# Finer chunks and an earlier issue schedule for reloading the spilled FFN activations in the down projection

A Trainium2 kernel in raw Bass, reviewed for correctness before it was run.

## The reference

~~~python
import math
import jax, jax.numpy as jnp
from jax import lax
import numpy as np
D_MODEL = 1024
BATCH = 1
SEQ = 1024
DEPTH = 1
N_MEM = 256
D_FF = 2816
D_POOL = 512
POOL_WINDOWS = (2, 4, 8, 16)
N_POOL_GROUPS = len(POOL_WINDOWS)
POOL_GROUP = D_POOL // N_POOL_GROUPS
D_SSM = 256
SSM_GROUP = 16
N_SSM_GROUPS = D_SSM // SSM_GROUP
SSM_STATE = 64
N_XHEADS = 4
XHEAD_DIM = D_MODEL // N_XHEADS
D_IN = D_POOL + D_SSM + 2 * D_MODEL
EPS = 1e-6
kernel_name = "hybrid_pool_s5_gated_encoder_layer"
def _rms_norm(v, g):
    vf = v.astype(jnp.float32)
    r = lax.rsqrt(jnp.mean(vf * vf, axis=-1, keepdims=True) + EPS)
    return (vf * r).astype(v.dtype) * g
def _swiglu(u, w_gate, w_up, w_down):
    return (jax.nn.silu(u @ w_gate) * (u @ w_up)) @ w_down
def _centred_pool_minus_self(v, window):
    L = v.shape[1]
    left = window // 2
    right = window - 1 - left
    c = jnp.concatenate([jnp.zeros_like(v[:, :1]), jnp.cumsum(v, axis=1)], axis=1)
    t = jnp.arange(L)
    lo = jnp.clip(t - left, 0, L)
    hi = jnp.clip(t + right + 1, 0, L)
    s = jnp.take(c, hi, axis=1) - jnp.take(c, lo, axis=1)
    cnt = (hi - lo).astype(jnp.float32)[None, :, None]
    return s / cnt - v
def _pool_mixer(p, pool_w, pool_scale):
    B_, L, _ = p.shape
    pf = p.astype(jnp.float32)
    groups = [
        _centred_pool_minus_self(pf[..., g * POOL_GROUP:(g + 1) * POOL_GROUP], w)
        for g, w in enumerate(POOL_WINDOWS)
    ]
    pooled = jnp.stack(groups, axis=2).astype(p.dtype)
    mixed = jnp.einsum('blgc,gcd->blgd', pooled, pool_w)
    return mixed.reshape(B_, L, D_POOL) * pool_scale
def _complex_linear_combine(e1, e2):
    a1r, a1i, b1r, b1i = e1
    a2r, a2i, b2r, b2i = e2
    ar = a2r * a1r - a2i * a1i
    ai = a2r * a1i + a2i * a1r
    br = a2r * b1r - a2i * b1i + b2r
    bi = a2r * b1i + a2i * b1r + b2i
    return (ar, ai, br, bi)
def _s5_bidirectional(s, a_re, a_im, log_dt, b_re, b_im, c_re, c_im, d_skip):
    B_, L, _ = s.shape
    uf = s.astype(jnp.float32).reshape(B_, L, N_SSM_GROUPS, SSM_GROUP)
    y = uf * d_skip.astype(jnp.float32).reshape(N_SSM_GROUPS, SSM_GROUP)
    for direction in range(2):
        ar = a_re[direction].astype(jnp.float32)
        ai = a_im[direction].astype(jnp.float32)
        dt = jnp.exp(log_dt[direction].astype(jnp.float32))[:, None]
        mag = jnp.exp(dt * ar)
        ang = dt * ai
        abr = mag * jnp.cos(ang)
        abi = mag * jnp.sin(ang)
        den = ar * ar + ai * ai
        nr = abr - 1.0
        qr = (nr * ar + abi * ai) / den
        qi = (abi * ar - nr * ai) / den
        br = b_re[direction].astype(jnp.float32)
        bi = b_im[direction].astype(jnp.float32)
        bbr = qr[..., None] * br - qi[..., None] * bi
        bbi = qr[..., None] * bi + qi[..., None] * br
        bur = jnp.einsum('gph,blgh->blgp', bbr, uf)
        bui = jnp.einsum('gph,blgh->blgp', bbi, uf)
        a_r = jnp.broadcast_to(abr, bur.shape)
        a_i = jnp.broadcast_to(abi, bur.shape)
        _, _, xr, xi = lax.associative_scan(
            _complex_linear_combine, (a_r, a_i, bur, bui), axis=1, reverse=(direction == 1))
        cr = c_re[direction].astype(jnp.float32)
        ci = c_im[direction].astype(jnp.float32)
        y = y + jnp.einsum('ghp,blgp->blgh', cr, xr) - jnp.einsum('ghp,blgp->blgh', ci, xi)
    return y.reshape(B_, L, D_SSM).astype(s.dtype)
def _cross_attention(u, mem_n, w_q, w_kv, w_xo):
    B_, L, _ = u.shape
    M = mem_n.shape[1]
    q = (u @ w_q).reshape(B_, L, N_XHEADS, XHEAD_DIM)
    kv = mem_n @ w_kv
    k = kv[..., :D_MODEL].reshape(B_, M, N_XHEADS, XHEAD_DIM)
    v = kv[..., D_MODEL:].reshape(B_, M, N_XHEADS, XHEAD_DIM)
    scores = jnp.einsum('blhd,bmhd->bhlm', q.astype(jnp.float32), k.astype(jnp.float32)) / math.sqrt(XHEAD_DIM)
    probs = jax.nn.softmax(scores, axis=-1).astype(u.dtype)
    o = jnp.einsum('bhlm,bmhd->blhd', probs, v).reshape(B_, L, D_MODEL)
    return o @ w_xo
def setup_inputs(seed: int = 0) -> dict:
    key = jax.random.key(seed)
    ks = iter(jax.random.split(key, 48))
    f32 = jnp.float32
    def nrm(shape, scale):
        return jax.random.normal(next(ks), shape, f32) * scale
    def gain(shape):
        return 1.0 + 0.02 * jax.random.normal(next(ks), shape, f32)
    L_ = DEPTH
    G, P, H = N_SSM_GROUPS, SSM_STATE, SSM_GROUP
    inp = {}
    inp['x'] = jax.random.normal(next(ks), (BATCH, SEQ, D_MODEL), f32)
    inp['mem'] = jax.random.normal(next(ks), (BATCH, N_MEM, D_MODEL), f32)
    inp['ffn1_norm'] = gain((L_, D_MODEL))
    inp['ffn1_w_gate'] = nrm((L_, D_MODEL, D_FF), D_MODEL ** -0.5)
    inp['ffn1_w_up'] = nrm((L_, D_MODEL, D_FF), D_MODEL ** -0.5)
    inp['ffn1_w_down'] = nrm((L_, D_FF, D_MODEL), D_FF ** -0.5)
    inp['mix_norm'] = gain((L_, D_MODEL))
    inp['w_in'] = nrm((L_, D_MODEL, D_IN), D_MODEL ** -0.5)
    inp['pool_w'] = nrm((L_, N_POOL_GROUPS, POOL_GROUP, POOL_GROUP), POOL_GROUP ** -0.5)
    inp['pool_scale'] = gain((L_, D_POOL))
    inp['w_pool_proj'] = nrm((L_, D_POOL, D_MODEL), D_POOL ** -0.5)
    a_re = -0.5 + 0.01 * jax.random.normal(next(ks), (L_, 2, G, P), f32)
    a_im = math.pi * jnp.arange(P, dtype=f32) + 0.01 * jax.random.normal(next(ks), (L_, 2, G, P), f32)
    inp['ssm_a_re'] = a_re
    inp['ssm_a_im'] = a_im
    inp['ssm_log_dt'] = jax.random.uniform(next(ks), (L_, 2, G), f32, math.log(1e-3), math.log(1e-1))
    inp['ssm_b_re'] = nrm((L_, 2, G, P, H), (2.0 * H) ** -0.5)
    inp['ssm_b_im'] = nrm((L_, 2, G, P, H), (2.0 * H) ** -0.5)
    inp['ssm_c_re'] = nrm((L_, 2, G, H, P), (2.0 * P) ** -0.5)
    inp['ssm_c_im'] = nrm((L_, 2, G, H, P), (2.0 * P) ** -0.5)
    inp['ssm_d'] = nrm((L_, D_SSM), 1.0)
    inp['w_glu_val'] = nrm((L_, D_SSM, D_MODEL), D_SSM ** -0.5)
    inp['w_glu_gate'] = nrm((L_, D_SSM, D_MODEL), D_SSM ** -0.5)
    inp['w_mix_out'] = nrm((L_, D_MODEL, D_MODEL), D_MODEL ** -0.5)
    inp['xattn_norm'] = gain((L_, D_MODEL))
    inp['mem_norm'] = gain((L_, D_MODEL))
    inp['w_q'] = nrm((L_, D_MODEL, D_MODEL), D_MODEL ** -0.5)
    inp['w_kv'] = nrm((L_, D_MODEL, 2 * D_MODEL), D_MODEL ** -0.5)
    inp['w_xo'] = nrm((L_, D_MODEL, D_MODEL), D_MODEL ** -0.5)
    inp['ffn2_norm'] = gain((L_, D_MODEL))
    inp['ffn2_w_gate'] = nrm((L_, D_MODEL, D_FF), D_MODEL ** -0.5)
    inp['ffn2_w_up'] = nrm((L_, D_MODEL, D_FF), D_MODEL ** -0.5)
    inp['ffn2_w_down'] = nrm((L_, D_FF, D_MODEL), D_FF ** -0.5)
    inp['final_norm'] = gain((D_MODEL,))
    return inp
def reference(x, mem, ffn1_norm, ffn1_w_gate, ffn1_w_up, ffn1_w_down,
              mix_norm, w_in, pool_w, pool_scale, w_pool_proj,
              ssm_a_re, ssm_a_im, ssm_log_dt, ssm_b_re, ssm_b_im, ssm_c_re, ssm_c_im, ssm_d,
              w_glu_val, w_glu_gate, w_mix_out,
              xattn_norm, mem_norm, w_q, w_kv, w_xo,
              ffn2_norm, ffn2_w_gate, ffn2_w_up, ffn2_w_down, final_norm):
    h = x
    for l in range(DEPTH):
        h = h + 0.5 * _swiglu(_rms_norm(h, ffn1_norm[l]), ffn1_w_gate[l], ffn1_w_up[l], ffn1_w_down[l])
        u = _rms_norm(h, mix_norm[l])
        proj = u @ w_in[l]
        p = proj[..., :D_POOL]
        s = proj[..., D_POOL:D_POOL + D_SSM]
        g_pool = proj[..., D_POOL + D_SSM:D_POOL + D_SSM + D_MODEL]
        g_ssm = proj[..., D_POOL + D_SSM + D_MODEL:]
        z_pool = _pool_mixer(p, pool_w[l], pool_scale[l]) @ w_pool_proj[l]
        y_ssm = jax.nn.gelu(_s5_bidirectional(s, ssm_a_re[l], ssm_a_im[l], ssm_log_dt[l],
                                              ssm_b_re[l], ssm_b_im[l], ssm_c_re[l], ssm_c_im[l], ssm_d[l]))
        z_ssm = (y_ssm @ w_glu_val[l]) * jax.nn.sigmoid(y_ssm @ w_glu_gate[l])
        merged = jax.nn.sigmoid(g_pool) * z_pool + jax.nn.sigmoid(g_ssm) * z_ssm
        h = h + merged @ w_mix_out[l]
        h = h + _cross_attention(_rms_norm(h, xattn_norm[l]), _rms_norm(mem, mem_norm[l]),
                                 w_q[l], w_kv[l], w_xo[l])
        h = h + 0.5 * _swiglu(_rms_norm(h, ffn2_norm[l]), ffn2_w_gate[l], ffn2_w_up[l], ffn2_w_down[l])
    return _rms_norm(h, final_norm)
_drawn_inputs = setup_inputs
def setup_inputs(seed=0):
    import zlib
    import numpy as np
    out = dict(_drawn_inputs(seed))
    spreads = {}
    factors = {'ffn1_norm': 6.446,
     'mix_norm': 5.587,
     'pool_scale': 6.9,
     'ssm_a_re': 64.0,
     'ssm_a_im': 28.928,
     'ssm_log_dt': 29.72,
     'ssm_b_re': 40.832,
     'ssm_b_im': 40.928,
     'ssm_c_re': 40.584,
     'ssm_c_im': 39.968,
     'xattn_norm': 8.0,
     'mem_norm': 8.0,
     'ffn2_norm': 27.736,
     'final_norm': 8.438}
    for name, (base, spread) in spreads.items():
        noise = np.random.default_rng([zlib.crc32(name.encode()), seed]).standard_normal(out[name].shape)
        drawn = base * np.exp(spread * noise) if base else spread * noise
        out[name] = __import__('jax').numpy.asarray(drawn.astype(out[name].dtype))
    for name, factor in factors.items():
        out[name] = (out[name] * factor).astype(out[name].dtype)
    return out
~~~

## The kernel before

This version passed the check below.

Parts that the change does not touch are left out, as marked.

~~~python
import numpy as np
import concourse.bass as bass
from concourse import mybir
from contextlib import ExitStack
F32 = mybir.dt.float32
F32R = mybir.dt.float32r
ALU = mybir.AluOpType
ACT = mybir.ActivationFunctionType
AX = mybir.AxisListType.X
P = 128
D = 1024
L = 1024
KT = D // P
HALF = 512
F_FF = 2816
FT = F_FF // P
N_MEM = 256
HEADS = 4
HD = D // HEADS
WINDOWS = (2, 4, 8, 16)
PAD = max(WINDOWS) // 2
G = 16
HG = 16
S = 64
T = P // HG
NC = L // T
PAIRS = G // 2
COLS = 2 * PAIRS
DIAGS = 2 * T - 1
EPS = 1e-6
RING = 6
KV_BUFFER = (0, 1, 2, 3, 0, 1, 2, 3, 0, 1, 2, 4, 0, 1, 2, 4)
KP, FP, MP = KT // 2, FT // 2, KT // 2
EARLY_GATES = 2
INV_2PI = float(np.float32(1 / (2 * np.pi)))
ROUND = 1.5 * 2.0 ** 23
TWO_PI_HI = 6.28125
TWO_PI_LO = float(np.float32(2 * np.pi - 6.28125))
PI_IN = 3.1415925
GU_ORDER = ("w11", "w12", "s2", "s1", "w22", "s3", "s4")
GU_FIRST = ("s1", "s2", "s3", "w22", "w11", "w12", "s4")
GU_X = {"w11": ("b", 0), "w12": ("b", 1), "s4": ("b", 2), "s1": ("t", 0), "s3": ("t", 1), "w22": ("t", 2), "s2": ("t", 3)}
GU_N = 7 * FT
COPIES_FIRST, ADDS_FIRST, ADDS = 2, 9, 7
TURN_AT = ((4, 0), (4, 2), (4, 4), (4, 6), (6, 0), (6, 2), (6, 4), (6, 6))
KERN_AT = ((10, 4), (10, 5), (14, 4), (14, 5))
TURN_OUT = tuple((n + (i + 2) // 7, (i + 2) % 7) for n, i in TURN_AT)
DN = (((0,), 0, (((0, 1), 1), ((1, 1), 1)), 2),
      ((2, 3, 1), 1, (((1, 0), 1), ((1, 1), -1)), 0),
      ((2, 0, -1), 3, (((1, 1), 1),), 1),
      ((0, 3, 1), 2, (((0, 0), 1), ((1, 1), 1)), 3),
      ((3,), 0, (((0, 0), 1), ((1, 0), 1)), 4),
      ((0, 1, 1), 3, (((0, 0), -1), ((0, 1), 1)), 5),
      ((1, 3, -1), 2, (((0, 0), 1),), 6))
ACT_CHUNKS = ((0, 4), (4, 8), (8, 10))
DN_TARGETS = [sum(len(x[2]) for x in DN[:k]) for k in range(len(DN) + 1)]
DN_N = len(DN) * FP
DN_STEPS, DN_BANKS, DN_EVACS = len(DN) * (FP - 1), len(DN) * MP, DN_TARGETS[-1] * MP
LAST_STEPS, LAST_SUMS, LAST_SPREAD, LAST_ROOT = 4, 1, 3, 73
LAST_ODD, LAST_ODD_ADDS = (58, 59, 60, 62), (63, 64, 66)
LAST_EVEN, LAST_EVEN_ADDS = (67, 68), (71, 72)
ODD_FIRST = (1, 3, 5, 7, 0, 2, 4, 6)
SUMS_AT, SPREAD_AT = (1, 1), (1, 6)
def bank_ring(f):
    uses = []
    for n in range(FT):
        for i in range(7):
            if f == 0:
                uses += [("turn", TURN_AT.index((n, i)))] if (n, i) in TURN_AT else []
                uses += [("kern", KERN_AT.index((n, i)))] if (n, i) in KERN_AT else []
            else:
                uses += [("sums",)] if (n, i) == SUMS_AT else [("spread", 0), ("spread", 1)] if (n, i) == SPREAD_AT else []
            uses.append(("gu", n, i))
    uses += [("dn", s, mp) for s in range(len(DN)) for mp in range(MP)]
    return uses
RING_USES = [bank_ring(f) for f in range(2)]
BANK_AT = [{use: k for k, use in enumerate(uses)} for uses in RING_USES]
class Tally:
    def __init__(self, sem):
        self.sem, self.n = sem, 0
    def add(self, k=1):
        self.n += k
        return self.n
    def at(self, back=0):
        return self.n - back
class Pass:
    def __init__(self, kind, key, halves, raw):
        self.kind, self.key, self.halves, self.raw = kind, key, halves, raw
        self.landed, self.load_after, self.after, self.part = [], 0, [], 0
        self.high = self.sum = 0
        self.low = self.release = None
def stage_units():
    kv = [("v", k) for k in range(KT)] + [("k", m) for m in range(KT)]
    mix = [("w_in", 4), ("w_in", 5)] + [("w_in", m) for m in range(4)] + [("w_in", 6 + m) for m in range(KT)]
    mix += [("pool_proj", j) for j in range(KT // 2)]
    for j in range(KT // 2):
        mix += [("w_in", 14 + 2 * j), ("w_in", 15 + 2 * j), ("glu", j)]
    mix += [("mix_out", m) for m in range(KT)]
    att = [("w_q", m) for m in range(KT)] + [("w_xo", m) for m in range(KT)]
    return kv, mix + att
def weight_plan():
    ops, holder = [], [None] * RING
    landed, last_read = [0] * 8, [[None, None] for _ in range(4)]
    lows = {"pool": 0, "dve": 0}
    at = units = unit_hi = high = sums = 0
    def take(kind, key, count, raw, low_by="pool"):
        nonlocal at
        at += at % count
        op = Pass(kind, key, [(at + k) % RING for k in range(count)], raw)
        at += count
        op.after = [holder[h].release for h in op.halves if holder[h]]
        for h in op.halves:
            holder[h] = op
        lows[low_by] += 1
        op.low = low_by, lows[low_by]
        ops.append(op)
        return op
    def arrive(raw, loads):
        after = sorted({x for r in raw for x in last_read[r] if x})
        for r in raw:
            landed[r] += 16 * loads
        return after, [(r, landed[r]) for r in raw]
    def arrive_part(r, part):
        landed[r + 4 * part] += 16
        return [last_read[r][part]], [(r + 4 * part, landed[r + 4 * part])]
    def unit():
        nonlocal units, unit_hi
        op = take("unit", units, 2, [units % 2])
        op.load_after, op.landed = arrive(op.raw, 1)
        units, unit_hi = units + 1, unit_hi + 1
        op.high, op.release = unit_hi, ("used", units)
        last_read[op.raw[0]] = [op.low, op.low]
    def ffn(f):
        nonlocal high, sums
        for n in range(FT):
            raw = [2 * ((n + 1 - f) % 2), 2 * ((n + 1 - f) % 2) + 1]
            after, where = arrive(raw, 1)
            order = GU_ORDER if n else GU_FIRST
            for i, name in enumerate(order):
                op = take("gu", (f, n, i, name), 1, raw)
# ... lines 141 to 149 left out
        for s, (w, *_) in enumerate(DN):
            for kp in range(FP):
                r = (first + (kp // 2 if s == 0 else (FP + 1) // 2 + (s - 1) * FP + kp)) % 4
                part = kp % 2 if s == 0 else 0
                after, where = arrive_part(r, part) if s == 0 else arrive([r], len(w[:2]))
                op = take("dn", (f, s, kp), 1, [r], "dve" if len(w) > 1 else "pool")
                op.load_after, op.landed, op.part = after, where, part
                high += 1
                op.high = high
                if len(w) > 1:
                    sums += 1
                    op.sum = sums
# ... lines 162 to 173 left out
def build(nc, a):
    ctx = ExitStack()
    with ctx:
        def sem(name):
            return ctx.enter_context(nc.semaphore(name))
        def tensors(where, specs):
            return [where.enter_context(nc.sbuf_tensor(n, s, d)) for n, s, d in specs]
# ... lines 181 to 244 left out
        ps = [ctx.enter_context(nc.psum_tensor(f"ps{i}", [P, 2, HALF], F32)) for i in range(4)]
        def scratch(name, shape, dt=F32):
            return nc.dram_tensor(name, shape, dt).ap()
# ... lines 248 to 251 left out
        d_h = scratch("d_h", (KT, P, L))
        d_act = scratch("d_act", (len(DN), FP, P, HALF))
        s_w_used, s_gstep, s_dstep, s_dbank = (sem(n) for n in ("w_used", "gu_op_done", "dn_step_done", "dn_bank_done"))
        released = {"used": s_w_used, "gstep": s_gstep, "dstep": s_dstep, "dbank": s_dbank}
# ... lines 256 to 291 left out
        s_gcopy, s_gadd, s_gate, s_silu, s_act, s_actst = (sem(n) for n in
            ("gu_bank_copied", "gu_bank_added", "gate_scaled", "silu_written", "act_written", "act_stored"))
        s_acts = [[sem(f"acts_loaded{b}_{c}") for c in range(len(ACT_CHUNKS))] for b in range(4)]
        s_xre, s_a_hi, s_a_lo, s_dev = (sem(n) for n in ("x_reloaded", "act_hi_written", "act_lo_written", "dn_bank_added"))
        s_bgo, s_bhi, s_bsq, s_badd = (sem(n) for n in ("h_tiles_final", "next_hi_written", "h_squared", "h_squares_added"))
# ... lines 297 to 300 left out
        ffn_ops = [[op for op in plan if op.kind != "unit" and op.key[0] == f] for f in range(2)]
        assert all(len(x) == GU_N + DN_N for x in ffn_ops)
        def gu_op(f, n, i):
            return ffn_ops[f][7 * n + i]
# ... lines 305 to 332 left out
        def acts_arrived(f, s, kp):
            if kp == FP - 1:
                return s_act, FP * (f + 1)
            c = [a0 <= kp < a1 for a0, a1 in ACT_CHUNKS].index(True)
            homes = [x[1] for x in DN]
            return s_acts[homes[s]][c], 16 * (f * homes.count(homes[s]) + homes[:s + 1].count(homes[s]))
# ... lines 339 to 348 left out
        NCA = PAIRS * (T + 1) * HG
# ... lines 350 to 360 left out
        NT = PAIRS * NC
        t_c, t_s = tables[:, 6 * L:7 * L], tables[:, 7 * L:8 * L]
        assert NT == L
        PL = {n: start_room[:, at:at + w] for n, at, w in (
            ("ar", 0, COLS), ("ai", COLS, COLS), ("ld", 2 * COLS, COLS))}
        o = 3 * COLS
        NE = COLS * (T + 1)
# ... lines 368 to 377 left out
        N_KEPT = 2 * NE + 2 * COLS * HG
        assert N_KEPT <= L
        KEPT_AT, KV_ROOM = 5 * L, 2 * L
# ... lines 381 to 405 left out
        def _(pe):
# ... lines 407 to 438 left out
            def three(out, whi, wlo, xhi, xlo, first, last, cols, done=False):
# ... lines 440 to 442 left out
                for c, (o_c, x_c) in enumerate(cols):
                    mm(o_c(out), wlo, x_c(xhi), False, last, done and c == len(cols) - 1)
            HALVES = [(lambda t, c=c: t[:, c, :], lambda x, c=c: x[:, c * HALF:(c + 1) * HALF]) for c in range(2)]
            def product(whi, wlo, xhi, xlo, tiles, t0=0, each=None, order=None):
# ... lines 447 to 479 left out
            def ffn(f):
                finished["pairs", f] = prod.n
                def wait_bank(*use):
# ... lines 483 to 492 left out
                    if before[0] == "dn":
                        s, mp = before[1:]
                        pe.wait_ge(s_dev, dn_evacs(f, s - 1) + (mp + 1) * len(DN[s][2]))
                    elif before[0] == "sums":
                        pe.wait_ge(s_diag, 1)
# ... lines 498 to 620 left out
            def half_kernels(k, wait_bank):
# ... lines 622 to 631 left out
                ins.then_inc(s_kern, 1)
            kv_loads = [0] * len(s_kvraw)
            def kv_weights(u):
                b = KV_BUFFER[u]
# ... lines 636 to 744 left out
                for m2 in range(2):
                    for gv in range(2):
                        product(whi, wlo, y_hi, y_lo, 2, t0=4 * m2 + 2 * gv)
                        if gv == 0:
                            finished["glu gate", 2 * j + m2] = prod.n
                owed[0] += 1
            for m in range(KT):
                unit_product(ua_hi, ua_lo, each=wait_dve if m == 0 else None, order=range(KT - 1, -1, -1))
            def scores(j):
                hd, c = j // 2, j % 2
                pair = take_pair()
                if c == 0:
                    pe.wait_ge(s_q, 2 * (hd + 1))
                    pe.wait_ge(s_k_in[hd % 2], 32 * (hd // 2 + 1))
                for t in range(4):
                    cols = slice(c * HALF + t * P, c * HALF + (t + 1) * P)
                    out = pair[:, t // 2, (t % 2) * N_MEM:(t % 2 + 1) * N_MEM]
                    for d in range(2):
                        qh, ql = ua_hi[:, 2 * hd + d, cols], ua_lo[:, 2 * hd + d, cols]
                        mm(out, qh, k_hi[:, hd % 2, d], d == 0, False)
                        mm(out, qh, k_lo[:, hd % 2, d], False, False)
                        mm(out, ql, k_hi[:, hd % 2, d], False, d == 1, done=(d == 1 and t == 3))
                finished["scores", j] = prod.n
            def turn(j):
                pair = take_pair()
                pe.wait_ge(s_prob, j + 1)
                for t in range(4):
                    for mt in range(2):
                        ins = nc.tensor.transpose(pair[:, mt, t * P:(t + 1) * P],
                                                  prob[:, j % 2, t, mt * P:(mt + 1) * P], ident[:])
                prod.add()
                ins.then_inc(s_prod, 1)
                finished["turn", j] = prod.n
            def attend(j):
                hd = j // 2
                pair = take_pair()
                wait_dve()
                if j % 2 == 0:
                    pe.wait_ge(s_v_in[hd % 2], 32 * (hd // 2 + 1))
                p_hi, p_lo = pt(j)
                for d in range(2):
                    for mt in range(2):
                        vh, vl = (x[:, hd % 2, mt, d * P:(d + 1) * P] for x in (v_hi, v_lo))
                        mm(pair[:, d], vh, p_hi[:, mt], mt == 0, False)
                        mm(pair[:, d], vh, p_lo[:, mt], False, False)
                        mm(pair[:, d], vl, p_hi[:, mt], False, mt == 1, done=(mt == 1 and d == 1))
                finished["attend", j] = prod.n
            opening(ub_hi, ub_lo)
            unit_product(ub_hi, ub_lo)
            scores(0)
            unit_product(ub_hi, ub_lo)
            scores(1)
            for j in range(2 * HEADS):
                if j + 2 < 2 * HEADS:
                    turn(j)
                    scores(j + 2)
                if j < 3:
                    unit_product(ub_hi, ub_lo)
                if 2 * HEADS - 3 <= j < 2 * HEADS - 1:
                    turn(j + 1)
                attend(j)
            wait_dve()
            for m in range(KT):
                unit_product(ua_hi, ua_lo)
            finished["w_xo"] = prod.n
            ffn(1)
            last_sums(0)
            last_spread(0)
            assert next(passes, None) is None
        @block.sync
        def _(sp):
            def act_store(f, p):
                sp.wait_ge(s_act, FP * f + p + 1)
                two = lambda t: t.rearrange("p (c x) -> p c x", c=2)
                for x, to in ((two(acc[:]), d_act[0:3:2, p]), (two(sq[:]), d_act[4:6, p]), (two(f_g[:, 0]), d_act[1:4:2, p])):
                    sp.dma_start(to.rearrange("c p x -> p c x"), x).then_inc(s_actst, 16)
                sp.dma_start(d_act[6, p], f_g[:, 1, 0:HALF]).then_inc(s_actst, 16)
            def act_load(f, s, c):
                k0, k1 = ACT_CHUNKS[c]
                t, k = act_home(s, k0)
                arrived, _ = acts_arrived(f, s, k0)
                sp.dma_start(t[:, k:k + k1 - k0], d_act[DN[s][3], k0:k1].rearrange("k p x -> p k x")).then_inc(arrived, 16)
            def before_down(f, d):
                if d == 0:
                    act_store(f, FP - 2)
                for s, first, emptied in ((2, 16, None), (3, 24, None), (4, 34, 0), (5, 46, 2), (6, 57, 3)):
                    if d == first and emptied is not None:
                        sp.wait_ge(s_a_lo, DN_N * f + FP * (emptied + 1))
                    if first <= d < first + len(ACT_CHUNKS):
                        act_load(f, s, d - first)
            def room(op):
                for by, count in op.load_after:
                    sp.wait_ge(s_w_low[by], count)
            def load_kv(u):
                b = KV_BUFFER[u]
                before = [p for p in range(u) if KV_BUFFER[p] == b]
                if before:
                    sp.wait_ge(s_kvused, before[-1] + 1)
                elif b == 4:
                    sp.wait_ge(s_fsp, 2)
                sp.dma_start(kv_home(u), a["kv"][u]).then_inc(s_kvraw[b], 16)
            def load_x(m):
                sp.dma_start(h[:, m], a["x"][m]).then_inc(s_x[m], 16)
            def store_values():
                sp.wait_ge(s_vlo, 2)
                for d, t in ((d_kv_hi, xt_hi), (d_kv_lo, xt_lo)):
                    sp.dma_start(d[1].rearrange("p (j c) -> p j c", j=4), t[:, :, KP - 2].bitcast(F32)).then_inc(s_vstore, 16)
            def store_keys(j):
                sp.wait_ge(s_klo, j + 1)
                for d, t in zip((d_kv_hi, d_kv_lo), k_out(j)):
                    sp.dma_start(d[0, :, j * HALF:(j + 1) * HALF], t.bitcast(F32)
                                 ).then_inc(s_lastst if j == KT // 2 - 1 else s_keyst, 16)
            sp.dma_start(gains[:], a["gains"]).then_inc(s_gains, 16)
            sp.dma_start(mem_t[:], a["mem"]).then_inc(s_mem, 16)
            load_kv(0)
            load_x(0)
            sp.dma_start(start_room[:, 0:n_prep], a["prep"]).then_inc(s_pl, 16)
            for u in range(1, 4):
                load_kv(u)
                load_x(2 * u - 1)
                load_x(2 * u)
            load_kv(4)
            load_x(KT - 1)
            load_kv(5)
            for op in plan:
                if op.kind == "unit":
                    room(op)
                    sp.dma_start(raw_half(op.raw[0]), a["weights"][op.key]).then_inc(raw_landed[op.raw[0]], 16)
                elif op.kind == "gu":
                    f, n, i, _ = op.key
                    if i:
                        continue
                    if n == 1:
                        if f == 0:
                            for u in range(6, 2 * KT - 2):
                                load_kv(u)
                            store_values()
                            load_kv(2 * KT - 2)
                            store_keys(0)
                            load_kv(2 * KT - 1)
                            store_keys(1)
                            store_keys(2)
                            sp.wait_ge(s_kvused, 2 * KT - 2)
                        else:
                            sp.wait_ge(s_prod, finished["w_xo"])
                    if f == 0 and n == 2:
                        store_keys(3)
                    if n >= 4 and n % 2 == 0:
                        act_store(f, n // 2 - 2)
                    if f == 0 and n == FT - 1:
                        sp.wait_ge(s_tabst, 64)
                        sp.wait_ge(s_fstore, 32)
                        sp.wait_ge(s_kstore, 32)
                        for m in range(KT):
                            sp.dma_start(h[:, m], a["x"][m]).then_inc(s_xre, 16)
                    room(op)
                    for q, r in enumerate(op.raw):
                        sp.dma_start(raw_half(r), a[f"gu{f + 1}"][n, :, 2 * q:2 * q + 2, :].rearrange("p b x -> p (b x)")
                                     ).then_inc(raw_landed[r], 16)
                else:
                    f, s, kp = op.key
                    before_down(f, s * FP + kp)
                    room(op)
                    for k, b in enumerate(DN[s][0][:2]):
                        sp.dma_start(raw_part(op, k), a[f"dn{f + 1}"][b, kp]).then_inc(raw_landed[op.landed[0][0]], 16)
            for c in (1, 0):
                for m in range(KT):
                    sp.wait_ge(s_final, KT * (1 - c) + m + 1)
                    at = slice(c * HALF, (c + 1) * HALF)
                    sp.dma_start(a["out"][m, :, at], h[:, m, at]).then_inc(s_out, 16)
            sp.wait_ge(s_out, 16 * 2 * KT)
        @block.gpsimd
        def _(pool):
            add = nc.gpsimd.tensor_tensor
            def landed(op, k=None):
# ... lines 920 to 991 left out
            def down(ops):
                def total(op):
                    w = DN[op.key[1]][0]
                    if len(w) > 1:
                        landed(op)
                        add(raw_part(op, 0), raw_part(op, 0), raw_part(op, 1),
                            op=ALU.add if w[2] > 0 else ALU.subtract).then_inc(s_w_sum, 1)
                for op in ops:
                    total(op)
                    if len(DN[op.key[1]][0]) == 1:
                        low(op, raw_part(op, 0))
            small = Tally(s_small)
# ... lines 1004 to 1068 left out
        def _(act):
# ... lines 1070 to 1126 left out
            def ffn(f, gi, weights_at, beside=lambda n, i: None, next_hi=None):
# ... lines 1128 to 1130 left out
                X = (sq, rn)
# ... lines 1132 to 1185 left out
                    for k in range(1, KP):
                        b_high(k)
                    t_high(0)
                    keys_high(0)
                    t_high(1)
                    keys_high(1)
                    act.wait_ge(s_vstore, 32)
                    t_high(2)
                    keys_high(2)
                    act.wait_ge(s_keyst, 32 * (KT // 2 - 1))
                    t_high(3)
                    keys_high(3)
                    act.wait_ge(s_xt_lo, 2 * KP)
                    load(p_c.rearrange("p q c x -> p (q c x)"), a["pl_c"], s_plc)
                if f == 0:
                    opening_normalised()
                else:
                    opening_raw()
                def copy(dst, n, i):
                    act.wait_ge(s_gstep, GU_N * f + 7 * n + i + 1)
                    nc.scalar.activation(dst, ffn_bank(f, "gu", n, i), ACT.Copy).then_inc(s_gcopy, 1)
                def silu(p, t):
                    if f == 0:
                        act.wait_ge(s_gadd, gadds(f, 2 * p))
                        nc.scalar.activation(f_g[:, t], f_g[:, t], ACT.Silu, scale=-1.0 if t else 1.0).then_inc(s_silu, 1)
                    else:
                        act.wait_ge(s_gate, 2 * p + (1 if t else 2))
                        nc.scalar.activation(f_g[:, t], f_g[:, t], ACT.Silu).then_inc(s_silu, 1)
                C0, C1 = slice(0, HALF), slice(HALF, L)
                for n in range(FT):
                    F = [(f_g[:, 0], f_g[:, 1]), (acc[:], sq[:])][n % 2]
                    for i in range(7):
                        j = 7 * n + i
                        if n == 0 and i == 3:
                            copy(F[0][:, C1], 0, 1)
                        if n == 0 and i == 4:
                            copy(F[0][:, C0], 0, 4)
                        if n and i == (0 if n % 2 else 3):
                            if n == 1:
                                if f == 1:
                                    act.wait_ge(s_norm, 5)
                                else:
                                    act.wait_ge(s_lastst, 32)
                            else:
                                act.wait_ge(s_actst, 64 * ((FP - 1) * f + n // 2))
                            copy(F[0][:, C0], n, 0)
                        if f == 1 and n == 1 and i == 1:
                            root()
                        if f == 1 and n == 1 and i == 6:
                            silu(0, 1)
                            silu(0, 0)
                        if n % 2 and (n > 1 or f == 0) and i < 2:
                            silu(n // 2, 1 - i)
                        beside(n, i)
                        if n == FT - 1:
                            first_acts(f, i)
                        if f == 0 or j:
                            block_high(ops[j + 6])
                        if n == FT - 1 and i >= 3:
                            act_high(f, i - 3)
                for d in range(DN_N):
                    if d + 4 < DN_N:
                        act_high(f, d + 4)
                    if GU_N + d + 6 < len(ops):
                        block_high(ops[GU_N + d + 6])
                    if d == 1:
                        first_acts(f, 7)
                    if f == 0:
                        finish_odd(d, f, next_hi, gi + 1)
                    else:
                        finish_half(d)
                if f == 0:
                    for q in range(MP):
                        act.wait_ge(s_bgo, MP + q + 1)
                        nc.scalar.activation(next_hi[:, 2 * q], h[:, 2 * q], ACT.Copy, scale=gains[:, gi + 1, 2 * q:2 * q + 1]
                                             ).then_inc(s_bhi, 1)
                    for q in range(MP):
                        square_next(f, MP + q, 2 * q)
                else:
                    for q in range(MP):
                        act.wait_ge(s_bgo, KT + 2 * MP + q + 1)
                        last_square(q, 0)
                    root(HALF // P)
            def first_acts(f, i):
                last = GU_N * f + 7 * (FT - 1)
                for at, s, c in ((1, 0, 0), (1, 0, 1), (2, 0, 2), (2, 1, 0), (7, 1, 1), (7, 1, 2)):
                    if at == i:
                        act.wait_ge(s_gstep, last + i)
                        k0, k1 = ACT_CHUNKS[c]
                        t, k = act_home(s, k0)
                        load(t[:, k:k + k1 - k0], d_act[DN[s][3], k0:k1].rearrange("k p x -> p k x"), acts_arrived(f, s, k0)[0])
            def last_square(q, c):
                at = slice(c * HALF, (c + 1) * HALF)
                nc.scalar.activation(last_squares(q, c), h[:, 2 * q, at], ACT.Square).then_inc(s_bsq, 1)
            def finish_half(d):
                if d in LAST_ODD:
                    q = LAST_ODD.index(d)
                    act.wait_ge(s_bgo, KT + q + 1)
                    if q == 0:
                        act.wait_ge(s_a_lo, DN_N + FP * 4)
                    if q == 3:
                        act.wait_ge(s_badd, KT - 2 + 1)
                    nc.scalar.activation((acc[:], rn[:], f_g[:, 0], rn[:])[q], h[:, 2 * q + 1], ACT.Square).then_inc(s_bsq, 1)
                if d in LAST_EVEN:
                    for q in (0, 1) if d == LAST_EVEN[0] else (2, 3):
                        act.wait_ge(s_bgo, KT + MP + q + 1)
                        if q == 0:
                            act.wait_ge(s_badd, KT - 2 + 3)
                        last_square(q, 1)
                if d == LAST_ROOT:
                    root(HALF // P)
            def act_high(f, d):
                s, k = d // FP, d % FP
                src = acts_at(s, k)
                act.wait_ge(*acts_arrived(f, s, k))
                if d < 4:
                    act.wait_ge(s_gstep, GU_N * f + 7 * (FT - 1) + 3)
                else:
                    name, count = dn_op(f, d - 4).release
                    act.wait_ge(released[name], count)
                nc.scalar.activation(xt_hi[:, 3, d % 4], src, ACT.Copy).then_inc(s_a_hi, 1)
            def square_next(f, q, m):
                if q > 2:
                    act.wait_ge(s_badd, (KT - 2) * f + q - 2)
                nc.scalar.activation((acc if q == 0 else (rn, sq)[q % 2])[:], h[:, m], ACT.Square).then_inc(s_bsq, 1)
            def finish_odd(d, f, next_hi, gi):
                first = FP * 5 + 5
                if first <= d < first + 2 * MP and (d - first) % 2 == 0:
                    m = d - first + 1
                    act.wait_ge(s_bgo, KT * f + m // 2 + 1)
                    if next_hi is not None:
                        nc.scalar.activation(next_hi[:, m], h[:, m], ACT.Copy, scale=gains[:, gi, m:m + 1]).then_inc(s_bhi, 1)
                if first + 2 * MP <= d < first + 4 * MP and (d - first) % 2 == 0:
                    q = (d - first) // 2 - MP
                    if q == 0:
                        act.wait_ge(s_a_lo, DN_N * f + FP * 6)
                    square_next(f, q, 2 * q + 1)
            def beside_gate_up(n, i):
                if (n, i) == (1, 3):
                    for dst, n in ((pscale, "pool_scale"), (dskip, "dskip"), (edge, "edge"), (eye, "eye"), (nidx, "nidx")):
                        load(dst[:], a[n], s_late)
                if (n, i) in TURN_OUT:
                    k = TURN_OUT.index((n, i))
                    act.wait_ge(s_turned, k + 1)
                    nc.scalar.activation(ee_quarter(k).rearrange("p c e x -> p (c e x)"), ffn_bank(0, "turn", k), ACT.Copy
                                         ).then_inc(s_eout, 1)
                    if k % 4 == 3:
                        act.wait_ge(s_eout, k + 1)
                        load(d_e[:, k // 4].rearrange("p r c -> p (r c)"),
                             ee[k // 4].rearrange("p q c e x -> p (q c e x)"), s_estore)
                if (n, i) in ((7, 5), (17, 5)):
                    act.wait_ge(s_rot, 1 if n == 7 else 3)
                    nc.scalar.activation(t_s, t_c, ACT.Sin)
                    nc.scalar.activation(t_c, t_c, ACT.Sin, scale=0.5).then_inc(s_trig, 1)
                if (n, i) in ((10, 3), (19, 3)):
                    dr = int(n == 19)
                    act.wait_ge(s_rot, 2 * dr + 2)
                    for k, t in enumerate((t_c, t_s)):
                        load(d_tab[:, k, dr * PAIRS:(dr + 1) * PAIRS].rearrange("p c n -> p (c n)"), t, s_tabst)
                if (n, i) in ((10, 3), (14, 3)):
                    dr = int(n == 14)
                    act.wait_ge(s_ca, dr + 1)
                    load(d_f[:, :, dr * PAIRS:(dr + 1) * PAIRS, :], ca.rearrange("p q c e x -> p q c (e x)"), s_fstore)
                if (n, i) == (15, 1):
                    act.wait_ge(s_kfinal, 1)
                    for k in range(2):
                        load(d_k[:, k::2, :], kp[k * HG:(k + 1) * HG].rearrange("p g d x -> p g (d x)"), s_kstore)
                if i in (1, 4) and 16 <= n < 16 + T // 2:
                    j = 2 * (n - 16) + i // 4
                    act.wait_ge(s_kstore, 32)
                    load(d_m[HG * j:HG * (j + 1)], d_k[:, :, (T - 1 - j) * HG:(T - 1 - j) * HG + P], s_mstore)
# ... lines 1357 to 1484 left out
        def _(dve):
# ... lines 1486 to 1716 left out
            def ffn(f, gi, new=None, behind=lambda n: None, next_lo=None):
# ... lines 1718 to 1822 left out
                F = [f_g[:, 0], f_g[:, 1]]
# ... lines 1824 to 1843 left out
                def scale(n, t):
                    F = [(f_g[:, 0], f_g[:, 1]), (acc[:], sq[:])][n % 2]
# ... lines 1846 to 1861 left out
                for n in range(1, FT):
                    F = [(f_g[:, 0], f_g[:, 1]), (acc[:], sq[:])][n % 2]
# ... lines 1864 to 1905 left out
                for d in range(4, DN_N):
# ... lines 1907 to 1912 left out
                    if s and 3 <= k < 3 + MP and not (f == 1 and s == 6):
                        evacuate(f, s - 1, k - 3)
                        if s == 5:
                            dve.wait_ge(s_dev, dn_evacs(f, 3) + (k - 2) * len(DN[4][2]))
                            first(finals)
                    if f == 0:
# ... lines 1919 to 1923 left out
                for mp in range(MP):
                    evacuate(f, len(DN) - 1, mp)
                    dve.wait_ge(s_dev, dn_evacs(f, len(DN) - 2) + mp + 1)
                    first(finals)
                    if mp and next_lo is not None:
# ... lines 1929 to 1957 left out
            def finish_half(d):
# ... lines 1959 to 1962 left out
                if d in (69, 70):
                    for mp in (0, 1) if d == 69 else (2, 3):
                        evacuate(1, 5, mp)
                        dve.wait_ge(s_dev, dn_evacs(1, 4) + (mp + 1) * len(DN[5][2]))
                        first(finals)
                if d in LAST_EVEN_ADDS:
                    for q in (0, 1) if d == LAST_EVEN_ADDS[0] else (2, 3):
                        add_last(q, 1)
            def act_sum(k, last=False):
# ... lines 1972 to 1977 left out
                if k == 2:
                    tt(acts_at(len(DN) - 1, FP - 1) if last else f_g[:, 1, C0], y[:, C0], y[:, C1], ALU.add)
                if k == 3:
                    tt(x[:, C1], x[:, C1], y[:, C1], ALU.subtract)
# ... lines 1982 to 1994 left out
            def evacuate(f, s, mp):
                dve.wait_ge(s_dbank, DN_BANKS * f + MP * s + mp + 1)
                dve.wait_ge(s_dev, dn_evacs(f, s - 1) + mp * len(DN[s][2]))
                bank = ffn_bank(f, "dn", s, mp)
                for (i, c), sign in DN[s][2]:
# ... lines 2000 to 2201 left out
def pack(inputs):
    w = {k: np.asarray(x)[0] for k, x in inputs.items() if k.startswith(("w_", "ffn")) and np.asarray(x).ndim == 3}
    kv, rest = stage_units()
    def cols(x, m, width=P):
        kt = x.shape[0] // P
        return x[:, m * P:(m + 1) * P].reshape(kt, P, P).transpose(1, 0, 2).reshape(P, kt * P)
    out = np.empty((len(kv + rest), P, D), np.float32)
    for u, (n, m) in enumerate(kv + rest):
        if n == "k":
# ... lines 2211 to 2221 left out
        out[u] = t
    arrays = {"kv": out[:len(kv)].copy(), "weights": out[len(kv):].copy()}
    for f in (1, 2):
        gu = np.stack([w[f"ffn{f}_w_gate"], w[f"ffn{f}_w_up"]]).reshape(2, KP, 2, P, FP, 2, P).transpose(4, 0, 5, 2, 3, 1, 6)
# ... lines 2226 to 2229 left out
def kernel(**inputs):
# ... lines 2231 to 2233 left out
    A = np.ascontiguousarray
# ... lines 2235 to 2255 left out
    arrays["eye"] = np.tile(np.eye(HG, dtype=np.float32), (2, 1))
# ... lines 2257 to 2263 left out
    aps = {n: nc.dram_tensor(f"in_{n}", x.shape, F32, kind="ExternalInput").ap() for n, x in arrays.items()}
    aps["out"] = nc.dram_tensor("out", (KT, P, L), F32, kind="ExternalOutput").ap()
# ... lines 2266 to 2269 left out
~~~

## The change

The seven activation combinations that the down projection consumes are spilled to `d_act` during gate-up and reloaded into four SBUF homes. The change cuts each reload into five chunks of two tiles instead of chunks of 4, 4 and 2. It issues the chunks on the sync queue every second weight step and starts them much earlier, so that activation traffic interleaves evenly with the `dn` weight loads and each product finds its operand already resident. The first two products, which the scalar queue loads, keep their gates and only use the finer chunks.

~~~diff
--- before.py
+++ after.py
@@ -51,9 +51,9 @@
       ((0, 3, 1), 2, (((0, 0), 1), ((1, 1), 1)), 3),
       ((3,), 0, (((0, 0), 1), ((1, 0), 1)), 4),
       ((0, 1, 1), 3, (((0, 0), -1), ((0, 1), 1)), 5),
       ((1, 3, -1), 2, (((0, 0), 1),), 6))
-ACT_CHUNKS = ((0, 4), (4, 8), (8, 10))
+ACT_CHUNKS = ((0, 2), (2, 4), (4, 6), (6, 8), (8, 10))
 DN_TARGETS = [sum(len(x[2]) for x in DN[:k]) for k in range(len(DN) + 1)]
 DN_N = len(DN) * FP
 DN_STEPS, DN_BANKS, DN_EVACS = len(DN) * (FP - 1), len(DN) * MP, DN_TARGETS[-1] * MP
 LAST_STEPS, LAST_SUMS, LAST_SPREAD, LAST_ROOT = 4, 1, 3, 73
@@ -826,13 +826,13 @@
                 sp.dma_start(t[:, k:k + k1 - k0], d_act[DN[s][3], k0:k1].rearrange("k p x -> p k x")).then_inc(arrived, 16)
             def before_down(f, d):
                 if d == 0:
                     act_store(f, FP - 2)
-                for s, first, emptied in ((2, 16, None), (3, 24, None), (4, 34, 0), (5, 46, 2), (6, 57, 3)):
+                for s, first, emptied in ((2, 4, None), (3, 14, None), (4, 24, 0), (5, 40, 2), (6, 51, 3)):
                     if d == first and emptied is not None:
                         sp.wait_ge(s_a_lo, DN_N * f + FP * (emptied + 1))
-                    if first <= d < first + len(ACT_CHUNKS):
-                        act_load(f, s, d - first)
+                    if first <= d < first + 2 * len(ACT_CHUNKS) and (d - first) % 2 == 0:
+                        act_load(f, s, (d - first) // 2)
             def room(op):
                 for by, count in op.load_after:
                     sp.wait_ge(s_w_low[by], count)
             def load_kv(u):
@@ -1267,9 +1267,10 @@
                         last_square(q, 0)
                     root(HALF // P)
             def first_acts(f, i):
                 last = GU_N * f + 7 * (FT - 1)
-                for at, s, c in ((1, 0, 0), (1, 0, 1), (2, 0, 2), (2, 1, 0), (7, 1, 1), (7, 1, 2)):
+                for at, s, c in ((1, 0, 0), (1, 0, 1), (1, 0, 2), (1, 0, 3), (2, 0, 4), (2, 1, 0), (2, 1, 1),
+                                 (7, 1, 2), (7, 1, 3), (7, 1, 4)):
                     if at == i:
                         act.wait_ge(s_gstep, last + i)
                         k0, k1 = ACT_CHUNKS[c]
                         t, k = act_home(s, k0)
~~~

## The check

The check is the build for the chip, then a run in the instruction-level simulator with its race detector on. The run must end, and the outputs must be finite and agree with the reference within bounds. The ways it can end:

A. it passes
B. a data race: two accesses to the same memory (SBUF, PSUM or DRAM) that nothing orders, a PSUM bank conflict among them
C. a semaphore race: a wait that different increments can meet, or an increment or clear that is not ordered with a wait and can change what the wait sees
D. deadlock or hang: instructions wait on each other for ever, whether the build finds the cycle, the simulator stops, or the run times out
E. NaN or inf turns up in an output or on the way
F. wrong values: finite, but they differ from the reference by more than the check allows
G. a read of memory that was never written or still holds another tile's data, or an access out of bounds
H. the build refuses the kernel: no space, an operand or instruction that the hardware rules do not allow, or a check of the builder such as low-precision accumulation
I. the chip stops the program with an error

## The review, before the run

`FP` is 11, `GU_N` is 154 and `DN_N` is 77. Product s covers d = 11s to 11s+10, and the homes by product are 0, 1, 3, 2, 0, 3, 2.

**Chunk bookkeeping: safe.** The pairs (0,2) to (8,10) subdivide the old chunks, so no chunk crosses a boundary that the old ones respected. `s_acts` is sized by `len(ACT_CHUNKS)`. `acts_arrived` finds c by range, and each load adds 16 to its own home and chunk semaphore. The cost is eight more semaphores, which is unlikely to exceed the 256 on the core, of which some are reserved.

**`first_acts`: safe.** Home 0 tiles 0-8 stay at gate 1, and tiles 8-10 at gate 2. Home 1 tiles 0-4 stay at gate 2, and tiles 4-10 at gate 7. These match the old gates tile for tile.

**Reused homes: safe.** The waits are `s_a_lo` at 11 (d=24), 33 (d=40) and 44 (d=51). Each covers the previous tenant of that home (s0, s2, s3).

**Deadlock: none found.** At d=40 the sync queue has issued weights through 39. The low part for d=32 needs PE only through step 28. At d=51 the low part for d=43 needs PE step 39. Both can progress.

**DRAM store before load: appears ordered.** The copies at n=18 wait for `s_actst` 576, so stores 0-8 are complete. That reaches the sync queue through bank reuse, PE release and `s_w_low` by d=4. Tile 9 is loaded at d=12, where the n=20 copies (640) are behind it.

**First tenancy of home 3: the least trusted place.** The entry changed from `(2, 16, None)` to `(2, 4, None)`. `None` means no wait on whoever used that memory before, so only the implicit order through `room` protects it.

`act_home` is not shown, but the visible code points to gate-up operand memory. The gates of `first_acts` fit homes 0 and 1 lying in the three "b" operand blocks: b0 is free after op 0, b1 after op 1, b2 after op 6. `act_high` reuses `xt_hi[:, 3]` only after `7 * (FT - 1) + 3`, when "s2" has finished with t3. Homes 2 and 3 then most naturally lie in t0-t2 of `xt_hi`/`xt_lo`. With `h`, raw, ring and scratch counted, there is hardly space for separate 20 KiB homes.

What the sync queue knows at each step:
- A weight's low part for op j needs a ring slot, and `RING = 6`, so it proves that PE finished op j-6.
- d=0..3 most likely reuse the raw halves of n=20. Their last low is op 146, which proves PE op 140, that is (20,0).
- `act_store(f, FP - 2)` at d=0 waits only for the activations of n=18 and 19.
- So chunk 0, issued at d=4 before `room` for d=4, can start while PE still has most of n=20 and all of n=21 to run. "s1", "w22" and "s3" there read t0, t2 and t1.
- d=6 and d=8 prove at most (21,0). d=10 proves about (21,2).
- Only `room` at d=11, which waits for the lows of d=4 and 5 (ops 158 and 159), proves PE op 153, (21,6).

So d=12 is the first step at which all gate-up reads are ordered before a load. The old start at 16 lay past it; four of the five new chunks lie before it. Home 2 at d=14 is safe. Even if the raw order began with the n=21 halves, d=4 would prove only (21,0), before t0-t2 are read for the last time.

The DMA would overwrite matmul operands that PE has still to read. The detector should report it before wrong values are compared.

**Residual doubt.** Winograd needs only three of the four base blocks, so a quarter of the "ua" area may be spare. If home 3 starts there, the early load is legal. The staging of homes 0 and 1 behind gate-up operations argues against that.

Numerics, shapes and dtypes are unchanged.

A 0.22, B 0.66, C 0.02, D 0.03, E 0.01, F 0.03, G 0.01, H 0.02, I 0.00

Forecast: B.

## The result

The version failed with a data race.

~~~text
RaceCondition: Single-core race (core 0)
WRITE(xt_hi) without proper synchronization with prior op READ(xt_hi) which is PE instruction #1895, but this WRITE is only synchronized with PE instructions through #1868. The current op is SDMA packets on HWDGE queue of SP (qSPDynamicHW) engines 0,1,2,3,4,5,6,7,8,9,10,11,12,13,14,15 (#133 on engine 0).
Prior Instruction I-2298 :  PE Matmult out=[dt.float32@ps1_set+512:[[1024, 128], [1, 512]]] in=[dt.float32r@xt_hi_set:[[8192, 128], [1, 512]], dt.float32r@w_lo_set+2560:[[3072, 128], [1, 128]]] start_tensor_calc=False stop_tensor_calc=False tile_size=(128, 128) tile_position=(0, 0) 
Current Instruction I-10433 :  SP DMACopy out=[dt.float32@xt_hi_set:[[8192, 128], [512, 2], [1, 512]]] in=[dt.float32@d_act_set+720896:[[512, 128], [65536, 2], [1, 512]]] queue=qSPDynamicHW mode=Copy oob_is_err=True cce_op=AluOpType.bypass single_packet=False ant_dge_precooked=True  update:S[acts_loaded3_0]+=16
~~~

## The repair

A later version passed the same check. Against the failing version:

~~~diff
--- before.py
+++ after.py
@@ -821,20 +821,22 @@
                 sp.dma_start(d_act[6, p], f_g[:, 1, 0:HALF]).then_inc(s_actst, 16)
             def act_load(f, s, c):
                 k0, k1 = ACT_CHUNKS[c]
                 t, k = act_home(s, k0)
                 arrived, _ = acts_arrived(f, s, k0)
                 sp.dma_start(t[:, k:k + k1 - k0], d_act[DN[s][3], k0:k1].rearrange("k p x -> p k x")).then_inc(arrived, 16)
             def before_down(f, d):
                 if d == 0:
                     act_store(f, FP - 2)
-                for s, first, emptied in ((2, 4, None), (3, 14, None), (4, 24, 0), (5, 40, 2), (6, 51, 3)):
-                    if d == first and emptied is not None:
+                for s, first, emptied in ((2, 6, None), (3, 16, None), (4, 26, 0), (5, 40, 2), (6, 51, 3)):
+                    if d == first and emptied is None:
+                        sp.wait_ge(s_gstep, GU_N * (f + 1))
+                    elif d == first:
                         sp.wait_ge(s_a_lo, DN_N * f + FP * (emptied + 1))
                     if first <= d < first + 2 * len(ACT_CHUNKS) and (d - first) % 2 == 0:
                         act_load(f, s, (d - first) // 2)
             def room(op):
                 for by, count in op.load_after:
                     sp.wait_ge(s_w_low[by], count)
             def load_kv(u):
                 b = KV_BUFFER[u]
                 before = [p for p in range(u) if KV_BUFFER[p] == b]
~~~

## Why

**What was hit.** The write fills `acts_loaded3_0`, which is home 3, chunk 0. Its source offset 720896 equals 11 · 128 · 512, so it starts at `d_act[1, 0]`. Home 3 and `d_act` index 1 occur together only in `DN[2]`. The load is therefore s = 2, c = 0, which the new entry `(2, 4, None)` issues at d = 4. It lands on the first two 512-element blocks of `xt_hi`. With 8192 elements per partition, read as four blocks of four 512-column slices, offset 0 is the first slice of t0, which among the gate-up ops only "s1" reads.

**What ordered the load.** `None` means no wait of its own, and `act_load` contains none. In the sync queue `before_down(f, s * FP + kp)` comes before `room(op)`, so at d = 4 the last `room` passed is that of d = 3.

If d = 0..3 reuse the raw halves of n = 20, their `load_after` is the low part of op 7 · 20 + 6 = 146. That low part needs its `RING = 6` slot back from op 140. So the load is known to follow PE only through (20,0). The starting raw half is among the lines left out.

**Tie to the tool's numbers.** The following rests on four things not printed: twelve matmuls per gate-up op (three products times `KP` = 4), no other numbered PE instruction among them, a weight ring that starts at slot 0 with the first FFN, and banks numbered in order through `ps`.

- The prior read uses `w_lo` offset 2560, which is slot 5 of 6. Op (20,3) is op 143, and 143 mod 6 = 5.
- Its output is the second bank of `ps1`, bank 3. In the first FFN, twelve "turn" and "kern" uses precede op 143, and 155 mod 8 = 3. Op (21,3) would give slot 0 and bank 2.
- From #1868 to #1895 is 27 instructions. If #1868 ends op 140, then ops 141 and 142 take 24, and the third matmul of op 143 is #1895. That is the `wlo` times `xhi` product of its first slice, the operand pair the tool prints.

So the write is ordered after (20,0) and may overtake the "s1" read in (20,3). "s1" of n = 21 would be exposed too. By the same count d = 6 and 8 prove at most (21,0) and d = 10 proves (21,2). Only the `room` of d = 11 covers (21,6). The old start of 16 lay beyond that point and was safe without a wait of its own.

**The repair.** The cure is `if d == first and emptied is None:` with `sp.wait_ge(s_gstep, GU_N * (f + 1))`. `s_gstep` counts gate-up ops finished on PE. ScalarE's `copy` uses the same count per op, `GU_N * f + 7 * n + i + 1`. All 154 ops of this FFN are then complete before the first load into home 3, and the sync queue's program order holds back the later chunks. This is a real ordering edge.

The same wait before s = 3 adds nothing by the count above, since d = 16 already lies past the `room` of d = 11. The `elif d == first:` line keeps the old `s_a_lo` waits.

The moves 4 to 6, 14 to 16 and 24 to 26 do not supply the ordering: a start at 6 without the wait would still race by this count. Starting at 6 lets the weights of d = 4 and 5 be issued before the queue stops. The wait with the old start of 4 was not run; from the shown lines it should also order the access, at the price of delaying those two loads.

The finer `ACT_CHUNKS` and the `first_acts` table stay untouched by the repair and passed with it. Not settled: where home 2 lies, and how often the read would really lose.

## On a chip

It could do harm: the architecture overview of the Trainium skill says engines synchronise only through semaphores and calls unsynchronised access to the same memory a real hazard, and no wait shown keeps this DMA behind the matmul. If the load lands first, activations replace part of the "s1" operand and the gate-up sums come out finite but wrong. No chip run is shown, so how often the timing would allow it is open.

## The review in hindsight

The review was right in letter, place and mechanism. The deciding step was to ask what `None` in `(2, 4, None)` leaves to guard the buffer, and then to turn the `room` waits into PE op numbers: "Their last low is op 146, which proves PE op 140, that is (20,0)." The tool's 27-instruction gap between #1868 and #1895 fits exactly that bound, with the read in (20,3).

`act_home` was left out, and the review inferred that home 3 lies in gate-up operand memory from the gates in `first_acts` and the reuse of `xt_hi[:, 3]`. The tool confirmed it with `xt_hi` at offset 0. The residual doubt about spare space in "ua" was fair with that line unseen.

Its table of what d = 6, 8, 10 and 11 prove also explains why moving the start to 6 alone would not have been enough. No real flaw shows in the argument.

## What to carry to other kernels

When a load is moved earlier, list every earlier reader and writer of its destination, and the writers of its source, and find the wait that orders each one. A "no wait needed" marker may have been true only because of where the load stood in its queue. Convert implicit back-pressure, such as ring slots and buffer reuse, into the last operation it proves complete, and compare that with the last operation that reads the buffer. If it falls short, wait on the reader's own completion count.
